# A change to a kernel

A Trainium2 kernel in Tile. Each change is traced through the code before it is run; then its result is given, and at the end why.

## The inputs

From the reference program:

~~~python
D_MODEL = 1024
BATCH = 1
SEQ = 256
DEPTH = 2
N_META = 16
BLOCK_Q = 128
HEAD_DIM = 128
FOX_HEADS = 4
SB_HEADS = 4
FOX_WIDTH = FOX_HEADS * HEAD_DIM
SB_WIDTH = SB_HEADS * HEAD_DIM
LRU_WIDTH = 512
LRU_BLOCKS = 8
LRU_BLOCK_DIM = LRU_WIDTH // LRU_BLOCKS
LRU_C = 8.0
CONV_WIDTH = 4
N_BRANCH = 3
D_FF = 2816
N_EXPERTS = 8
TOP_K = 2
D_FF_EXPERT = 3584
N_DENSE = (DEPTH + 1) // 2
N_MOE = DEPTH // 2
RMS_EPS = 1e-6
NEG = -1e30
SPLIT_SIZES = (3 * FOX_WIDTH, FOX_HEADS, 3 * SB_WIDTH, LRU_WIDTH, LRU_WIDTH, N_BRANCH * D_MODEL)
IN_COLS = 3 * FOX_WIDTH + FOX_HEADS + 3 * SB_WIDTH + 2 * LRU_WIDTH + N_BRANCH * D_MODEL
kernel_name = 'hybrid_fox_stickbreak_rglru_moe'
_drawn_inputs = setup_inputs
def setup_inputs(seed: int = 0) -> dict:
    key = jax.random.key(seed)
    ks = iter(jax.random.split(key, 40))
    f32 = jnp.float32
    def nrm(shape, scale):
        return jax.random.normal(next(ks), shape, f32) * scale
    u = jax.random.uniform(next(ks), (DEPTH, LRU_WIDTH), f32, 0.9, 0.999)
    a_base = u ** (1.0 / LRU_C)
    lru_lambda = jnp.log(a_base) - jnp.log1p(-a_base)
    return {
        'x': nrm((BATCH, SEQ, D_MODEL), 1.0),
        'meta_tokens': nrm((N_META, D_MODEL), 1.0),
        'g_mix': 1.0 + nrm((DEPTH, D_MODEL), 0.02),
        'w_in': nrm((DEPTH, D_MODEL, IN_COLS), D_MODEL ** -0.5),
        'b_forget': 3.0 + nrm((DEPTH, FOX_HEADS), 0.5),
        'b_gate': nrm((DEPTH, N_BRANCH * D_MODEL), 0.02),
        'conv_w': nrm((DEPTH, CONV_WIDTH, LRU_WIDTH), CONV_WIDTH ** -0.5),
        'conv_b': nrm((DEPTH, LRU_WIDTH), 0.02),
        'lru_wa': nrm((DEPTH, LRU_BLOCKS, LRU_BLOCK_DIM, LRU_BLOCK_DIM), LRU_BLOCK_DIM ** -0.5),
        'lru_ba': nrm((DEPTH, LRU_WIDTH), 0.02),
        'lru_wx': nrm((DEPTH, LRU_BLOCKS, LRU_BLOCK_DIM, LRU_BLOCK_DIM), LRU_BLOCK_DIM ** -0.5),
        'lru_bx': nrm((DEPTH, LRU_WIDTH), 0.02),
        'lru_lambda': lru_lambda,
        'w_fox_o': nrm((DEPTH, FOX_WIDTH, D_MODEL), FOX_WIDTH ** -0.5),
        'w_sb_o': nrm((DEPTH, SB_WIDTH, D_MODEL), SB_WIDTH ** -0.5),
        'w_lru_o': nrm((DEPTH, LRU_WIDTH, D_MODEL), LRU_WIDTH ** -0.5),
        'w_out': nrm((DEPTH, D_MODEL, D_MODEL), D_MODEL ** -0.5),
        'g_ffn': 1.0 + nrm((DEPTH, D_MODEL), 0.02),
        'ffn_w_gate': nrm((N_DENSE, D_MODEL, D_FF), D_MODEL ** -0.5),
        'ffn_w_up': nrm((N_DENSE, D_MODEL, D_FF), D_MODEL ** -0.5),
        'ffn_w_down': nrm((N_DENSE, D_FF, D_MODEL), D_FF ** -0.5),
        'router_w': nrm((N_MOE, D_MODEL, N_EXPERTS), D_MODEL ** -0.5),
        'moe_w_gate': nrm((N_MOE, N_EXPERTS, D_MODEL, D_FF_EXPERT), D_MODEL ** -0.5),
        'moe_w_up': nrm((N_MOE, N_EXPERTS, D_MODEL, D_FF_EXPERT), D_MODEL ** -0.5),
        'moe_w_down': nrm((N_MOE, N_EXPERTS, D_FF_EXPERT, D_MODEL), D_FF_EXPERT ** -0.5),
        'g_final': 1.0 + nrm((D_MODEL,), 0.02),
    }
def setup_inputs(seed=0):
    import zlib
    import numpy as np
    out = dict(_drawn_inputs(seed))
    spreads = {}
    factors = {'b_gate': 2.87, 'lru_ba': 12.923, 'lru_bx': 7.556, 'g_final': 7.935}
    for name, (base, spread) in spreads.items():
        noise = np.random.default_rng([zlib.crc32(name.encode()), seed]).standard_normal(out[name].shape)
        drawn = base * np.exp(spread * noise) if base else spread * noise
        out[name] = __import__('jax').numpy.asarray(drawn.astype(out[name].dtype))
    for name, factor in factors.items():
        out[name] = (out[name] * factor).astype(out[name].dtype)
    return out
~~~

## The kernel

This version passes the check below. Parts that the changes do not touch are left out, as marked.

~~~python
import math
from contextlib import ExitStack
import concourse.bass as bass
import concourse.tile as tile
from concourse import mybir
F32 = mybir.dt.float32
F32R = mybir.dt.float32r
BF16 = mybir.dt.bfloat16
I32 = mybir.dt.int32
AF = mybir.ActivationFunctionType
OP = mybir.AluOpType
AX = mybir.AxisListType
PSUM = bass.MemoryType.PSUM
P = 128
D = 1024
KD = D // P
N_META = 16
SEQ = 256
T = N_META + SEQ
DEPTH = 2
HEADS = 4
LT = 4
CONV = 4
FT = 22
NEXP = 8
FE = 3584
FJ = FE // 512
EPS = 1e-6
NEG = -1e30
QSCALE = 128 ** -0.5
UNIT = 2048
HALF = 1024
DENSE_UNITS = 109
EXP_UNITS = 42
UNITS = DENSE_UNITS + NEXP * EXP_UNITS
def expert_order():
    seq = []
    for e0 in range(0, NEXP, 2):
        steps = [("gu", e, j) for e in (e0, e0 + 1) for j in range(FJ)]
        for i, (_, e, j) in enumerate(steps):
            seq.append(("gu", e, j))
            if i:
                seq.append(("d",) + steps[i - 1][1:])
        seq.append(("d",) + steps[-1][1:])
    return seq
_PCOLS = [
# ... lines 47 to 50 left out
POFF = {}
# ... lines 52 to 55 left out
PCOLS = _o
QT = ((0, 16, 416), (16, 128, 272), (144, 128, 0))
class Stream:
    def __init__(self, nc, w, raws, hl, nhl, first, last):
        self.nc, self.w = nc, w
        self.ring = list(raws)
        self.at = 0
        self.hl, self.nhl = hl, nhl
        self.next_dma, self.end = first, last
        self.next_hi = self.next_lo = 2 * first
        self.cur = 2 * first - 1
        self.units, self.halves = {}, {}
        self.pos = 0
    def more(self, *makers):
        n = len(makers)
        self.ring = self.ring[self.at:] + self.ring[:self.at] + list(makers)
        self.at = len(self.ring) - n
        for _ in range(n):
            self.dma()
    def dma(self, halves=False):
        if self.next_dma >= self.end:
            return
        t = self.ring[self.at]()
        self.at = (self.at + 1) % len(self.ring)
        if halves:
            for i in range(2):
                self.nc.sync.dma_start(t[:, i * HALF:(i + 1) * HALF], self.w[self.next_dma][:, i * HALF:(i + 1) * HALF])
        else:
            self.nc.sync.dma_start(t, self.w[self.next_dma])
        self.units[self.next_dma] = t
        self.next_dma += 1
    def high(self):
        h = self.next_hi
        u, s = divmod(h, 2)
        src = self.units[u][:, s * HALF:(s + 1) * HALF]
        hi = self.hl.tile([P, HALF], F32R, name="whi", bufs=self.nhl + 1)
        self.nc.scalar.activation(hi, src, AF.Copy)
        self.halves[h] = [hi, src]
        self.next_hi += 1
    def low(self):
        h = self.next_lo
        hi, src = self.halves[h]
        lo = self.hl.tile([P, HALF], F32R, name="wlo", bufs=self.nhl)
        self.nc.vector.tensor_tensor(lo, src, hi.bitcast(F32), op=OP.subtract)
        self.halves[h] = (hi, lo)
        self.next_lo += 1
        if h % 2:
            del self.units[h // 2]
            self.dma()
    def ahead(self, n):
        while self.next_hi < min(self.cur + n + 1, 2 * self.end):
            self.high()
        while self.next_lo < min(self.cur + n, 2 * self.end):
            self.low()
    def block(self, width):
        if self.pos % HALF == 0:
            self.halves.pop(self.cur, None)
            self.cur += 1
            self.ahead(self.nhl)
        o = self.pos % HALF
        self.pos += width
        hi, lo = self.halves[self.cur]
        return hi[:, o:o + width], lo[:, o:o + width]
def build(tc, nc, A, out, dbg=None):
    ctx = ExitStack()
    with ctx:
        ctx.enter_context(tc.manual_schedule())
        _build(ctx, tc, nc, A, out, dbg or {})
def _build(ctx, tc, nc, A, out, dbg):
    V, S, G, PE = nc.vector, nc.scalar, nc.gpsimd, nc.tensor
    w = A["w"]
    NRAW, NHL, NRAWB, NRAWC = 5, 4, 4, 0
    def units_of(pool, n):
        return [lambda: pool.tile([P, UNIT], F32, name="raw")] * n
    const = ctx.enter_context(tc.tile_pool(name="const", bufs=1))
    rawp = ctx.enter_context(tc.tile_pool(name="rawp", bufs=NRAW))
    hlp = ctx.enter_context(tc.tile_pool(name="hlp", bufs=NHL))
    psum = ctx.enter_context(tc.tile_pool(name="psum", bufs=1, space=PSUM))
    dense = ExitStack()
    late = ctx.enter_context(tc.tile_pool(name="late", bufs=1, side="right"))
    def late_tile(nm):
        return late.tile([P, KD, T], F32R, name=nm)
    def late_unit(nm):
        return lambda: late_tile(nm).rearrange("p c t -> p (c t)")[:, :UNIT].bitcast(F32)
    dn = dense.enter_context(tc.tile_pool(name="dn", bufs=1, side="right"))
    BANKS = {"acc": 3, "s": 2, "t": 2, "o": 1}
    turn = [0, ("acc", "s", "t", "acc", "s", "t", "acc")]
    def wide():
        turn[0] += 1
        return bank(turn[1][turn[0] % len(turn[1])])
    def bank(tag):
        return psum.tile([P, 512], F32, name=tag, bufs=BANKS[tag])
    par = const.tile([P, PCOLS], F32, name="par")
    S.dma_start(par, A["par"])
    hA = dn.tile([P, KD, T], F32, name="hT")
    hT = [hA[:, c, :] for c in range(KD)]
    hsrc = A["hT"].rearrange("p (c t) -> p c t", c=KD)
    nc.sync.dma_start(hA[:, 0:2, :], hsrc[:, 0:2, :])
    st = Stream(nc, w, units_of(rawp, NRAW), hlp, NHL, 0, dbg.get("units", UNITS))
    st.dma(True)
    for c in range(2, KD, 2):
        nc.sync.dma_start(hA[:, c:c + 2, :], hsrc[:, c:c + 2, :])
    for _ in range(NRAW - 1):
        st.dma()
    def pp(name, layer, n, j=0):
        o, c = POFF[name]
        per = c // DEPTH
        return par[:, o + layer * per + j:o + layer * per + j + n]
    ones = const.tile([P, P], F32, name="ones")
    G.memset(ones, 1.0)
    onesr = const.tile([P, P], F32R, name="onesr")
    G.tensor_copy(onesr, ones)
    eps = const.tile([P, 1], F32, name="eps")
    G.memset(eps, EPS)
    warm = const.tile([P, 1], F32, name="warm")
    S.activation(warm, eps, AF.Square)
    ident = const.tile([P, P], F32, name="ident")
    G.memset(ident, 0.0)
    G.affine_select(ident, ident, pattern=[[-1, P]], compare_op=OP.not_equal, fill=1.0, base=0,
                    channel_multiplier=1)
    def mm3(ps, wh, wl, xh, xl, start, stop):
        PE.matmul(ps, lhsT=wh, rhs=xh, start=start, stop=False)
        PE.matmul(ps, lhsT=wh, rhs=xl, start=False, stop=False)
        PE.matmul(ps, lhsT=wl, rhs=xh, start=False, stop=stop)
    def split_to(hi, lo, src):
        S.activation(hi, src, AF.Copy)
        V.tensor_tensor(lo, src, hi.bitcast(F32), op=OP.subtract)
    def log1p_a(x, a, b):
        V.tensor_scalar(a, x, 2.0, None, op0=OP.add)
        V.reciprocal(a, a)
        V.tensor_tensor(a, x, a, op=OP.mult)
        V.tensor_tensor(b, a, a, op=OP.mult)
    def log1p_b(a, b, c, ks=(15, 13, 11, 9, 7, 5, 3, 1)):
        for k in ks:
            if k == 15:
                V.tensor_scalar(c, b, 1.0 / 17, None, op0=OP.mult)
            V.scalar_tensor_tensor(c, c, 1.0 / k, b if k > 1 else a, op0=OP.add, op1=OP.mult)
            if k == 1:
                V.tensor_scalar(c, c, 2.0, None, op0=OP.mult)
    lo_, lc = POFF["lam"]
    c8 = const.tile([P, 2, lc], F32, name="c8")
    def softplus_steps():
        lam = par[:, lo_:lo_ + lc]
        tm = [const.tile([P, lc], F32, name=f"sp{i}") for i in range(4)]
# ... lines 200 to 211 left out
    class Norm:
        def __init__(self, g, layer):
            self.g, self.layer = g, layer
            self.ps = bank("o")
            self.sq = {}
            self.h, self.l = [], []
            self.xs = [late_tile("xh"), late_tile("xl")]
        def split(self, c):
            g = pp(self.g, self.layer, 1, c)
            a, b = (x[:, c, :] for x in self.xs)
            S.activation(a, hT[c], AF.Copy, scale=g)
            V.scalar_tensor_tensor(b, hT[c], g, a.bitcast(F32), op0=OP.mult, op1=OP.subtract)
            self.h.append(a)
            self.l.append(b)
        def square(self, c, last=False):
            sq = dn.tile([P, T], F32, name="sq", bufs=2)
            S.activation(sq, hT[c], AF.Square)
            self.sq[c] = [sq]
            if not last:
                sh = dn.tile([P, T], F32R, name="sqh", bufs=2)
                sl = dn.tile([P, T], F32R, name="sql", bufs=2)
                split_to(sh, sl, sq)
                self.sq[c] = [sh, sl]
        def sums(self, c):
            q = self.sq.pop(c)
            for i, x in enumerate(q):
                PE.matmul(self.ps[:, :T], lhsT=ones if len(q) == 1 else onesr, rhs=x, start=c == 0 and i == 0,
                          stop=c == KD - 1 and i == len(q) - 1)
        def rstd(self):
            r = dn.tile([P, T], F32, name="rstd", bufs=2)
            S.activation(r, self.ps[:, :T], AF.Sqrt, bias=eps, scale=1.0 / D)
            V.reciprocal(r, r)
            return r
    def gemm(x, n, a, kn, t0=0):
        for k in range(kn):
            wh, wl = st.block(P)
            mm3(a[:, :n], wh, wl, x.h[k][:, t0:t0 + n], x.l[k][:, t0:t0 + n], k == 0, k == kn - 1)
        return a
    class Pair:
        def __init__(self, h, l):
            self.h, self.l = h, l
    def mixer(layer, nm, head_start, tile_done):
        q0 = 0 if layer == 0 else N_META
        NQ = T - q0
        qts = [q for q in QT if q[0] >= q0]
        mxa, mx = ExitStack(), ExitStack()
        with mxa:
            wa = mxa.enter_context(tc.tile_pool(name=f"mixa{layer}", bufs=2, side="right"))
            wk = mx.enter_context(tc.tile_pool(name=f"mix{layer}", bufs=2, side="right"))
            lw = wk.tile([P, 2 * LT * P], F32, name="lw", bufs=1)
            S.dma_start(lw, A["lruw"][layer])
            one_row = wk.tile([P, T], F32, name="one_row", bufs=1)
            G.memset(one_row, 1.0)
            maskF = wk.tile([P, 432], F32, name="maskF", bufs=1)
            maskS = wk.tile([P, 432], F32, name="maskS", bufs=1)
# ... lines 267 to 277 left out
            def take(**need):
                while any(free[k] < n for k, n in need.items()):
                    yield
                for k, n in need.items():
                    free[k] -= n
            def give(**had):
                for k, n in had.items():
                    free[k] += n
            def tick():
                while ready and len(active) < 4:
                    active.append(ready.pop(0))
                for g in list(active):
                    try:
                        next(g)
                    except StopIteration:
                        active.remove(g)
            def col_tile(t0):
                return gemm(nm, T - t0, bank("acc"), KD, t0)
            wfg = wk.tile([P, KD, HEADS], F32, name="wfg", bufs=1)
            cT = wk.tile([HEADS, T], F32, name="cT", bufs=1)
            ct = wk.tile([P, 3, HEADS], F32, name="ct", bufs=1)
            V.tensor_tensor(wfg, pp("wf", layer, 32).rearrange("p (k h) -> p k h", h=HEADS),
                            pp("g_mix", layer, 8)[:, :, None].to_broadcast([P, KD, HEADS]), op=OP.mult)
            def forget():
                yield
                f = bank("t")
                for k in range(KD):
                    PE.matmul(f[:HEADS, :T], lhsT=wfg[:, k, :], rhs=hT[k], start=k == 0, stop=k == KD - 1)
                yield
                fa = wk.tile([P, LT, T], F32, name="lr", bufs=1)
# ... lines 308 to 321 left out
                p = bank("t")
                for i, (t0, nq, c0) in enumerate(QT):
                    if t0 >= q0:
                        PE.matmul(p[:nq, i * HEADS:(i + 1) * HEADS], lhsT=cT[:, t0:t0 + nq],
                                  rhs=ident[:HEADS, :HEADS], start=True, stop=True)
                for i, (t0, nq, c0) in enumerate(QT):
                    if t0 >= q0:
                        V.tensor_copy(ct[:nq, i, :], p[:nq, i * HEADS:(i + 1) * HEADS])
                decay.append(True)
            def head(kind, h, q, k, v, aoh, aol):
                fox = kind == "fox"
# ... lines 333 to 345 left out
                vn = wk.tile([P, 3 * P], F32, name="vn", bufs=3)
# ... lines 347 to 352 left out
                p = wk.tile([P, 432], F32, name="p")
                if fox:
                    mp = bank("t")
                    PE.matmul(mp[:, :T], lhsT=ident[:HEADS, h:h + 1].to_broadcast([HEADS, P]), rhs=cT, start=True, stop=True)
                    mc = wk.tile([P, 432], F32, name="z")
# ... lines 358 to 361 left out
                    red = wk.tile([P, 8], F32, name="red")
# ... lines 363 to 386 left out
                else:
                    z = wk.tile([P, 432], F32, name="z")
# ... lines 389 to 423 left out
                t1 = wk.tile([P, 384], F32, name="t1")
                t0_ = wk.tile([16, T], F32, name="t0")
# ... lines 426 to 435 left out
            def lru(xp, xg, dst):
                u = wk.tile([P, LT, T], F32, name="lu", bufs=1)
# ... lines 438 to 443 left out
                r = wk.tile([P, LT, T], F32, name="lr", bufs=1)
                gi = wk.tile([P, LT, T + CONV - 1], F32, name="lx", bufs=1)[:, :, :T]
                sg = wk.tile([P, LT, T], F32, name="lsg", bufs=1)
# ... lines 447 to 490 left out
            def ao_tiles(nm_):
                return [(wa.tile([P, T], F32R, name=f"{nm_}h{h}", bufs=1), wa.tile([P, T], F32R, name=f"{nm_}l{h}", bufs=1))
                        for h in range(HEADS)]
# ... lines 494 to 497 left out
            def attention(kind):
                nonlocal rstd
                held = []
                def evac(a, n_, h, kv):
                    t = wk.tile([P, T], F32, name=n_, bufs=3)
                    if n_ == "q":
                        V.scalar_tensor_tensor(t[:, :NQ], a[:, :NQ], QSCALE, rstd[:, q0:], op0=OP.mult, op1=OP.mult)
                    else:
                        V.tensor_tensor(t if kind == "fox" else t[:, ::-1], a[:, :T], rstd, op=OP.mult)
                    kv.append(t)
                    if n_ == "v":
                        ready.append(head(kind, h, *kv, *ao[kind][h]))
                for h in range(HEADS):
                    kv = []
                    for n_ in ("q", "k", "v"):
                        t0 = q0 if n_ == "q" else 0
                        a = gemm(nm, T - t0, bank("acc") if rstd is not None else wide(), KD, t0)
                        held.append((a, n_, h, kv))
                        if rstd is None:
                            rstd = head_start(len(held) - 1)
                            if rstd is not None:
                                ready.append(forget())
                        if rstd is not None:
                            for x in held:
                                evac(*x)
# ... lines 523 to 525 left out
            if layer == 0:
                ready.append(softplus_steps())
            attention("sb")
            xp = wk.tile([P, LT, CONV - 1 + T], F32, name="lx", bufs=1)
            xg = wk.tile([P, LT, T], F32, name="lxg", bufs=1)
# ... lines 531 to 535 left out
            for c in range(LT):
                a = col_tile(q0)
                V.tensor_tensor(xg[:, c, :NQ], a[:, :NQ], rstd[:, q0:], op=OP.mult)
                if c == 0:
                    ready.append(lru(xp, xg, ao["lru"]))
                tick()
            mg = [wa.tile([P, T], F32, name=f"mg{c}", bufs=1) for c in range(KD)]
            mp_ = Pair([], [])
            def merged(c, step):
                if step == 0:
                    b_, i_ = ("fox", "sb")[c // HEADS], c % HEADS
                    mp_.h.append(wa.tile([P, T], F32R, name=f"{b_}h{i_}", bufs=1))
                    mp_.l.append(wa.tile([P, T], F32R, name=f"{b_}l{i_}", bufs=1))
                    S.activation(mp_.h[c][:, :NQ], mg[c][:, :NQ], AF.Copy)
                else:
                    V.tensor_tensor(mp_.l[c][:, :NQ], mg[c][:, :NQ], mp_.h[c][:, :NQ].bitcast(F32), op=OP.subtract)
            for bi, b in enumerate(("fox", "sb", "lru")):
# ... lines 553 to 558 left out
                src = Pair([x[0] for x in ao[b]], [x[1] for x in ao[b]])
                acc = wide if b == "lru" else (lambda: bank("acc"))
                for c in range(KD):
                    a = gemm(nm, NQ, acc(), KD, q0)
                    if layer == 1 and bi == 2 and c == KD - 1:
                        st.more(late_unit("xh"), late_unit("xl"))
                    g = wa.tile([P, T], F32, name="g")
                    V.tensor_tensor(g[:, :NQ], a[:, :NQ], rstd[:, q0:], op=OP.mult)
                    if bi == 2 and c:
                        merged(c - 1, 0)
                    tick()
                    y = gemm(src, NQ, acc(), HEADS)
                    S.activation(g[:, :NQ], g[:, :NQ], AF.Sigmoid, bias=pp("b_gate", layer, 1, bi * KD + c))
                    if bi == 2 and c:
                        merged(c - 1, 1)
                    if bi == 0:
                        V.tensor_tensor(mg[c][:, :NQ], y[:, :NQ], g[:, :NQ], op=OP.mult)
                    else:
                        V.tensor_tensor(g[:, :NQ], y[:, :NQ], g[:, :NQ], op=OP.mult)
                        V.tensor_tensor(mg[c][:, :NQ], mg[c][:, :NQ], g[:, :NQ], op=OP.add)
            if layer == 1:
                st.more(late_unit("lt"))
            merged(KD - 1, 0)
            merged(KD - 1, 1)
# ... lines 583 to 586 left out
    def norm_steps(nm):
        def done(c):
            if c:
                nm.split(c - 1)
                nm.square(c - 1)
            if c > 1:
                nm.sums(c - 2)
            if c == KD - 1:
                nm.split(c)
                nm.square(c, last=True)
        def finish(i=0):
            nm.sums(KD - 2)
            nm.sums(KD - 1)
            return nm.rstd()
        return done, finish
    def ffn(nm, head_start, tile_done):
        fx = ExitStack()
        with fx:
            wk = fx.enter_context(tc.tile_pool(name="ffn", bufs=2, side="right"))
            hid = Pair([], [])
            rstd = None
            held = None
            def hidden(step):
                if held is None:
                    return
                f, s = held
                if step == 0:
                    hid.h.append(wk.tile([P, T], F32R, name=f"hh{f}", bufs=1))
                    hid.l.append(wk.tile([P, T], F32R, name=f"hl{f}", bufs=1))
                    S.activation(hid.h[f], s, AF.Copy)
                else:
                    V.tensor_tensor(hid.l[f], s, hid.h[f].bitcast(F32), op=OP.subtract)
            for f in range(FT):
                g_ = gemm(nm, T, wide(), KD)
                if rstd is None:
                    rstd = head_start()
                g = wk.tile([P, T], F32, name="g")
                s = wk.tile([P, T], F32, name="s")
# ... lines 625 to 633 left out
            for c in range(KD):
                a = gemm(hid, T, wide(), FT)
                g = wk.tile([P, T], F32, name="g")
                V.tensor_tensor(g, a[:, :T], rstd, op=OP.mult)
# ... lines 638 to 640 left out
    n0.split(0)
    st.high()
    st.low()
    for c in range(1, KD):
        n0.split(c)
    def first_sums(i):
        if i < 4:
            n0.square(2 * i)
            n0.square(2 * i + 1)
        if i:
            n0.sums(2 * i - 2)
            n0.sums(2 * i - 1)
        return n0.rstd() if i == 4 else None
    n1 = None
    def mk(name, layer):
        hold = {}
        def done(c):
            if c == 0:
                hold["n"] = Norm(name, layer)
                hold["s"] = norm_steps(hold["n"])
            hold["s"][0](c)
        return hold, done
    em = {}
    def before_last():
        rb = ctx.enter_context(tc.tile_pool(name="rawb", bufs=NRAWB))
        me = em["pool"] = ctx.enter_context(tc.tile_pool(name="moe_early", bufs=1))
        em["rawb"] = rb
        st.more(*units_of(rb, NRAWB))
        em["nh"] = me.tile([P, 2, D], F32R, name="nh")
        em["nl"] = me.tile([P, 2, D], F32R, name="nl")
        em["acc"] = [[me.tile([P, 512], F32, name=f"hacc{t}{d}") for d in range(2)] for t in range(2)]
        em["sqs"] = me.tile([P, 256], F32, name="sqs")
        em["ssq8"] = me.tile([P, 2, 4], F32, name="ssq8")
        tri = me.tile([P, P], BF16, name="tri")
        oneb = me.tile([P, P], BF16, name="oneb")
        lower = me.tile([P, NEXP, NEXP], F32, name="lower")
        slots = me.tile([P, P], F32, name="slots")
        G.affine_select(tri, ones, pattern=[[1, P]], compare_op=OP.is_gt, fill=0.0, base=0, channel_multiplier=-1)
        G.tensor_copy(oneb, ones)
        G.affine_select(lower, ones[:, :64].rearrange("p (a b) -> p a b", a=NEXP), pattern=[[1, NEXP], [-1, NEXP]],
                        compare_op=OP.is_gt, fill=0.0, base=0, channel_multiplier=0)
        G.iota(slots, pattern=[[1, P]], base=0, channel_multiplier=0, allow_small_or_imprecise_dtypes=True)
        for k_, v_ in (("tri", tri), ("oneb", oneb), ("lower", lower), ("slots", slots)):
            em[k_] = v_
        rg = em["rg"] = me.tile([P, KD, NEXP], F32, name="rg")
        o, c = POFF["router"]
        V.tensor_tensor(rg, par[:, o:o + c].rearrange("p (k e) -> p k e", e=NEXP),
                        pp("g_ffn", 1, 8)[:, :, None].to_broadcast([P, KD, NEXP]), op=OP.mult)
        turn[1] = ("acc", "s")
    def by_tokens(c):
        if c == 0:
            em["lg"] = [bank("t") for _ in range(2)]
        if c % 2 == 0:
            em["tp"] = bank("o")
        p = em["tp"].rearrange("p (t c f) -> p t c f", t=2, c=2)
        for t in range(2):
            tok = hT[c][:, N_META + t * P:N_META + (t + 1) * P]
            PE.matmul(em["lg"][t][:, :NEXP], lhsT=tok, rhs=em["rg"][:, c, :], start=c == 0, stop=c == KD - 1)
            PE.transpose(p[:, t, c % 2, :], tok, ident)
        if c % 2:
            d = slice((c - 1) * P, (c + 1) * P)
            split_to(em["nh"][:, :, d], em["nl"][:, :, d], em["tp"].rearrange("p (t f) -> p t f", t=2))
            for t in range(2):
                a = part(t, c)
                G.tensor_tensor(a, em["nh"][:, t, d].bitcast(F32), em["nl"][:, t, d].bitcast(F32), op=OP.add)
    def part(t, c):
        return em["acc"][t][c // 4][:, (c // 2 % 2) * 256:(c // 2 % 2 + 1) * 256]
    def squares(c):
        for t in range(2):
            S.activation(em["sqs"], part(t, c), AF.Square, accum_out=em["ssq8"][:, t, c // 2:c // 2 + 1])
    def last_done(c):
        if c:
            by_tokens(c - 1)
            if c > 3 and c % 2 == 0:
                squares(c - 3)
        if c == KD - 1:
            squares(c - 2)
            by_tokens(c)
            squares(c)
    h1, d1 = mk("g_ffn", 0)
    mixer(0, n0, first_sums, d1)
    if dbg.get("stop") != "mix0":
        h2, d2 = mk("g_mix", 1)
        ffn(h1["n"], h1["s"][1], d2)
    if not dbg.get("stop"):
        mixer(1, h2["n"], h2["s"][1], last_done)
    if dbg.get("dump"):
        for c in range(KD):
            nc.sync.dma_start(out[:, c * T:(c + 1) * T], hT[c])
        dense.close()
        return
    dense.close()
    mo = ctx.enter_context(tc.tile_pool(name="moe", bufs=2))
    NH, NL, acc = em["nh"], em["nl"], em["acc"]
    tri, oneb, lower, slots = em["tri"], em["oneb"], em["lower"], em["slots"]
    def one(shape, dt, nm):
        return mo.tile(shape, dt, name=nm, bufs=1)
    more = []
    if NRAWC:
        more = units_of(ctx.enter_context(tc.tile_pool(name="rawc", bufs=NRAWC)), NRAWC)
        st.more(*more)
    L = one([P, 2, NEXP], F32, "L")
    for t in range(2):
        V.tensor_copy(L[:, t, :], em["lg"][t][:, :NEXP])
    big = [P, 2, NEXP, NEXP]
    gt, eq = one(big, F32, "gt"), one(big, F32, "eq")
    Lj = L[:, :, None, :].to_broadcast(big)
    Le = L[:, :, :, None].to_broadcast(big)
    V.tensor_tensor(gt, Lj, Le, op=OP.is_gt)
    V.tensor_tensor(eq, Lj, Le, op=OP.is_equal)
    V.tensor_tensor(eq, eq, lower[:, None].to_broadcast(big), op=OP.mult)
    V.tensor_tensor(gt, gt, eq, op=OP.add)
    sel = one([P, 2, NEXP], F32, "sel")
    selb = one([P, 2, NEXP], BF16, "selb")
    V.tensor_reduce(sel, gt, axis=AX.X, op=OP.add)
    V.tensor_scalar(selb, sel, 2.0, None, op0=OP.is_lt)
    V.tensor_scalar(sel, sel, 2.0, None, op0=OP.is_lt)
    pp_ = bank("o")
    PE.matmul(pp_[:, 0:8], lhsT=tri, rhs=selb[:, 0, :], start=True, stop=True)
    PE.matmul(pp_[:, 8:16], lhsT=oneb, rhs=selb[:, 0, :], start=True, stop=False)
    PE.matmul(pp_[:, 8:16], lhsT=tri, rhs=selb[:, 1, :], start=False, stop=True)
    PE.matmul(pp_[:, 16:24], lhsT=oneb, rhs=selb[:, 0, :], start=True, stop=False)
    PE.matmul(pp_[:, 16:24], lhsT=oneb, rhs=selb[:, 1, :], start=False, stop=True)
    pos = one([P, 2, NEXP], F32, "pos")
    V.scalar_tensor_tensor(pos, pp_[:, :16].rearrange("p (t e) -> p t e", t=2), 1.0, sel, op0=OP.add, op1=OP.mult)
    V.tensor_scalar(pos, pos, -1.0, None, op0=OP.add)
    OH = {}
    def onehot(pair):
        OH[pair] = [mo.tile([P, 2, P], F32R, name=f"oh{t}", bufs=2) for t in range(2)]
        for i in range(2):
            for t in range(2):
                e = 2 * pair + i
                V.tensor_scalar(OH[pair][t][:, i, :], slots, pos[:, t, e:e + 1], None, op0=OP.is_equal)
    xgh = one([P, KD, 2 * P], F32R, "xgh")
    xgl = one([P, KD, 2 * P], F32R, "xgl")
    def gather(pair, c2, tag):
        p = bank(tag)
        for c in range(2):
            cc = 2 * c2 + c
            for i, src in enumerate((NH, NL)):
                for t in range(2):
                    PE.matmul(p[:, c * 256:(c + 1) * 256], lhsT=src[:, t, cc * P:(cc + 1) * P],
                              rhs=OH[pair][t], start=i + t == 0, stop=i + t == 2)
        for c in range(2):
            cc = 2 * c2 + c
            g = pp("g_ffn", 1, 1, cc)
            S.activation(xgh[:, cc, :], p[:, c * 256:(c + 1) * 256], AF.Copy, scale=g)
        for c in range(2):
            cc = 2 * c2 + c
            g = pp("g_ffn", 1, 1, cc)
            V.scalar_tensor_tensor(xgl[:, cc, :], p[:, c * 256:(c + 1) * 256], g, xgh[:, cc, :].bitcast(F32),
                                   op0=OP.mult, op1=OP.subtract)
    ssq = one([P, 2], F32, "ssq")
    comb = one([P, 2, NEXP], F32, "comb")
    mx_ = one([P, 2], F32, "mx")
    rs = one([P, NEXP], F32, "rs")
    cnt = one([P, 1], F32, "cnt")
    cnti = one([P, 1], I32, "cnti")
    V.tensor_reduce(cnt, pp_[:, 16:24], axis=AX.X, op=OP.max)
    onehot(0)
    V.tensor_reduce(ssq, em["ssq8"], axis=AX.X, op=OP.add)
    S.activation(ssq, ssq, AF.Sqrt, bias=eps, scale=1.0 / D)
    V.reciprocal(ssq, ssq)
    for c2 in range(4):
        gather(0, c2, ("acc", "s")[c2 % 2])
    V.tensor_copy(cnti, cnt)
    def token_weights():
        for t in range(2):
            V.tensor_scalar(L[:, t, :], L[:, t, :], ssq[:, t:t + 1], None, op0=OP.mult)
        V.tensor_reduce(mx_, L, axis=AX.X, op=OP.max)
        V.tensor_tensor(comb, L, mx_[:, :, None].to_broadcast([P, 2, NEXP]), op=OP.subtract)
        S.activation(comb, comb, AF.Exp)
        V.tensor_tensor(comb, comb, sel, op=OP.mult)
        V.tensor_reduce(mx_, comb, axis=AX.X, op=OP.add)
        V.reciprocal(mx_, mx_)
        V.tensor_tensor(comb, comb, mx_[:, :, None].to_broadcast([P, 2, NEXP]), op=OP.mult)
    def slot_rms(pair):
        p = bank("o")
        for i in range(2):
            for t in range(2):
                PE.matmul(p[:, i:i + 1], lhsT=OH[pair][t][:, i, :].bitcast(F32), rhs=ssq[:, t:t + 1], start=t == 0, stop=t == 1)
        V.tensor_copy(rs[:, 2 * pair:2 * pair + 2], p[:, :2])
    def transpose_h(h, dst):
        p = bank("acc")
        for b in range(4):
            PE.transpose(p[:, b * P:(b + 1) * P], h[:, b * P:(b + 1) * P], ident)
        split_to(dst[0], dst[1], p)
    def slots_by_token(e, oht):
        p = bank("o")
        for t in range(2):
            PE.transpose(p[:, t * P:(t + 1) * P], OH[e // 2][t][:, e % 2, :].bitcast(F32), ident)
        S.activation(oht, p[:, :256], AF.Copy)
    def scatter(e, oht, yh, yl, t, d, tag="o"):
        p = bank(tag)
        cs = slice(d * 512, (d + 1) * 512)
        PE.matmul(p, lhsT=oht[:, t * P:(t + 1) * P], rhs=yh[:, cs], start=True, stop=False)
        PE.matmul(p, lhsT=oht[:, t * P:(t + 1) * P], rhs=yl[:, cs], start=False, stop=True)
        V.scalar_tensor_tensor(acc[t][d], p, comb[:, t, e:e + 1], acc[t][d], op0=OP.mult, op1=OP.add)
    def experts(st, first):
        hid, dn_, oht = {}, {}, {}
        pending = []
        if not first:
            onehot(0)
            for c2 in range(4):
                gather(0, c2, ("acc", "s")[c2 % 2])
        slot_rms(0)
        def hidden(e, j):
            if (e, j) in hid and hid[e, j][2] is not None:
                h = hid[e, j][2]
                hid[e, j][2] = None
                transpose_h(h, hid[e, j])
        last = None
        for n, (kind, e, j) in enumerate(expert_order()):
            so = (e % 2) * P
            ev = slice(e, e + 1)
            if kind == "gu":
                gu = []
                for m in range(2):
                    a = bank(("acc", "s")[m])
                    for k in range(KD):
                        if k == 4 and m == 0 and pending:
                            pending.pop(0)()
                        if k == 0 and m == 1 and last:
                            hidden(*last)
                        if k == 4 and m == 1 and pending:
                            pending.pop(0)()
                        wh, wl = st.block(512)
                        mm3(a, xgh[:, k, so:so + P], xgl[:, k, so:so + P], wh, wl, k == 0, k == KD - 1)
                    gu.append(a)
                s = mo.tile([P, 512], F32, name="es")
                S.activation(s, gu[0], AF.Silu, scale=rs[:, ev])
                V.scalar_tensor_tensor(s, gu[1], rs[:, ev], s, op0=OP.mult, op1=OP.mult)
                hid[e, j] = [mo.tile([P, 512], F32R, name="eh"), mo.tile([P, 512], F32R, name="el"), s]
                last = (e, j)
                if first and n == 0:
                    token_weights()
                if first and n == 5:
                    load_count()
                if e % 2 and j == FJ - 2 and e + 1 < NEXP:
                    onehot(e // 2 + 1)
                continue
            if e % 2 and j == FJ - 1:
                hidden(e, j)
                if e + 1 < NEXP:
                    for c2 in range(4):
                        gather(e // 2 + 1, c2, ("s", "acc")[c2 % 2])
                    slot_rms(e // 2 + 1)
            if j == 0:
                dn_[e] = [bank("t"), bank("t")]
                oht[e] = mo.tile([P, 2 * P], F32R, name="oht", bufs=1)
                pending.append(lambda e=e: slots_by_token(e, oht[e]))
            hh, hl, _ = hid.pop((e, j))
            for k in range(4):
                for a in dn_[e]:
                    wh, wl = st.block(512)
                    mm3(a, hh[:, k * P:(k + 1) * P], hl[:, k * P:(k + 1) * P], wh, wl, j == k == 0,
                        j == FJ - 1 and k == 3)
            if j == FJ - 1:
                yh = mo.tile([P, D], F32R, name="yh", bufs=1)
                yl = mo.tile([P, D], F32R, name="yl", bufs=1)
                for i, a in enumerate(dn_[e]):
                    split_to(yh[:, i * 512:(i + 1) * 512], yl[:, i * 512:(i + 1) * 512], a)
                if e == NEXP - 1:
                    S.activation(mx_, ssq, AF.Sqrt)
                tags = ("o", "acc", "acc", "acc") if e == NEXP - 1 else ("o",) * 4
                for i in range(4):
                    pending.append(lambda e=e, yh=yh, yl=yl, t=i // 2, d=i % 2, g=tags[i]:
                                   scatter(e, oht[e], yh, yl, t, d, g))
        while pending:
            pending.pop(0)()
    gfin = [None, None]
    def g_final():
        o = POFF["g_final"][0]
        for d in range(2):
            gfin[d] = bank("s")
            for c in range(4):
                PE.matmul(gfin[d][:, c * P:(c + 1) * P], lhsT=par[:, o + 4 * d + c:o + 4 * d + c + 1].to_broadcast([P, P]),
                          rhs=ident, start=True, stop=True)
    loaded = []
    def load_count():
        loaded.append(nc.values_load(cnti[0:1, 0:1], min_val=0, max_val=SEQ,
                                     skip_runtime_bounds_check_because="a count of at most SEQ tokens"))
    experts(st, True)
    most = loaded[0]
    with tc.If(most > P):
        V.tensor_scalar(pos, pos, -float(P), None, op0=OP.add)
        ring = units_of(rawp, NRAW) + units_of(em["rawb"], NRAWB) + [late_unit(n) for n in ("xh", "xl", "lt")] + more
        again = Stream(nc, w, ring, hlp, NHL, DENSE_UNITS, UNITS)
        for _ in ring:
            again.dma()
        experts(again, False)
    g_final()
    scratch = mo.tile([P, 512], F32, name="es")
    s4 = one([P, 2, 2], F32, "s4")
    for t in range(2):
        for d in range(2):
            S.activation(scratch, acc[t][d], AF.Square, accum_out=s4[:, t, d:d + 1])
    for t in range(2):
        V.tensor_tensor(ssq[:, t:t + 1], s4[:, t, 0:1], s4[:, t, 1:2], op=OP.add)
        S.activation(ssq[:, t:t + 1], ssq[:, t:t + 1], AF.Sqrt, bias=eps, scale=1.0 / D)
        V.reciprocal(ssq[:, t:t + 1], ssq[:, t:t + 1])
        for d in range(2):
            cs = slice(d * 512, (d + 1) * 512)
            V.scalar_tensor_tensor(acc[t][d], acc[t][d], ssq[:, t:t + 1], gfin[d], op0=OP.mult, op1=OP.mult)
            nc.sync.dma_start(out[t * P:(t + 1) * P, cs], acc[t][d])
def lay_out(inp, units=UNITS):
    import numpy as np
# ... lines 948 to 952 left out
    def put(name, a):
        o, c = POFF[name]
        par[:a.shape[0], o:o + c] = a
    def feat(a):
        a = a.reshape(DEPTH, -1, P)
        return a.reshape(-1, P).T
# ... lines 959 to 969 left out
    put("g_final", x["g_final"].reshape(KD, P).T)
    put("router", x["router_w"][0].reshape(KD, P, NEXP).transpose(1, 0, 2).reshape(P, -1))
    lruw = np.zeros((DEPTH, P, 2, LT, P), f32)
    for i, n in enumerate(("lru_wa", "lru_wx")):
        for b in range(2):
            lruw[:, b * 64:(b + 1) * 64, i, :, b * 64:(b + 1) * 64] = \
# ... lines 976 to 979 left out
    def emit(blk):
        u, o = pos
        if u < units:
            n = blk.shape[1]
            w[u, :, o:o + n] = blk
        pos[1] += blk.shape[1]
        if pos[1] == UNIT:
            pos[0] += 1
            pos[1] = 0
    def cols(m, c0, width=P):
        for k in range(m.shape[0] // P):
            emit(m[k * P:(k + 1) * P, c0:c0 + width])
    base = {"fox": 0, "sb": 1540}
    for layer in range(DEPTH):
        wi = x["w_in"][layer]
        for b in ("fox", "sb", "lru"):
            if b == "lru":
                for c in range(2 * LT):
                    cols(wi, 3076 + c * P)
            else:
                for hd in range(HEADS):
                    for j in range(3):
# ... lines 1002 to 1015 left out
    if units > DENSE_UNITS:
        for kind, e, j in expert_order():
            if kind == "gu":
                cols(x["moe_w_gate"][0, e], j * 512, 512)
                cols(x["moe_w_up"][0, e], j * 512, 512)
            else:
                for k in range(4 * j, 4 * j + 4):
                    emit(x["moe_w_down"][0, e, k * P:(k + 1) * P])
        assert pos == [UNITS, 0], pos
    return {"w": w, "hT": hT, "par": par, "lruw": lruw}
def kernel(**inputs):
    import numpy as np
    import concourse.bacc as bacc
    from concourse.bass_utils import run_bass_kernel_spmd
    arrays = lay_out(inputs)
    nc = bacc.Bacc("TRN2", target_bir_lowering=False, num_devices=1)
    A = {k: nc.dram_tensor(k, a.shape, mybir.dt.from_np(a.dtype), kind="ExternalInput").ap() for k, a in arrays.items()}
    o = nc.dram_tensor("out", (SEQ, D), F32, kind="ExternalOutput").ap()
    with tile.TileContext(nc) as tc:
        build(tc, nc, A, o)
    r = run_bass_kernel_spmd(nc, [arrays], core_ids=[0])
    return r.results[0]["out"].reshape(1, SEQ, D)
~~~

## The check

Each version is built for the chip and then run in the instruction-level simulator with its race detector on. The run must end, and the outputs must be finite and agree with the reference within bounds. A version can fail by a data race, a semaphore race, a deadlock, NaN or inf, wrong values, a read of memory that it has not written, or a refusal by the build. The simulator fills memory that was never written with NaN and refuses most reads of bytes that still belong to an earlier tile. Tile gives a tile its slot at its first write; tiles of one tag take their slots in the order in which the code first writes them, while other ready work may be reordered; a deadlock over slots is found when the kernel is built.

## Change 1, to the kernel above

~~~diff
--- before.py
+++ after.py
@@ -124,7 +124,7 @@
 def _build(ctx, tc, nc, A, out, dbg):
     V, S, G, PE = nc.vector, nc.scalar, nc.gpsimd, nc.tensor
     w = A["w"]
-    NRAW, NHL, NRAWB, NRAWC = 5, 4, 4, 0
+    NRAW, NHL, NRAWB, NRAWC = 5, 4, 4, 2
     def units_of(pool, n):
         return [lambda: pool.tile([P, UNIT], F32, name="raw")] * n
     const = ctx.enter_context(tc.tile_pool(name="const", bufs=1))
@@ -161,9 +161,9 @@
         o, c = POFF[name]
         per = c // DEPTH
         return par[:, o + layer * per + j:o + layer * per + j + n]
-    ones = const.tile([P, P], F32, name="ones")
+    ones = dn.tile([P, P], F32, name="ones")
     G.memset(ones, 1.0)
-    onesr = const.tile([P, P], F32R, name="onesr")
+    onesr = dn.tile([P, P], F32R, name="onesr")
     G.tensor_copy(onesr, ones)
     eps = const.tile([P, 1], F32, name="eps")
     G.memset(eps, EPS)
@@ -669,7 +669,7 @@
         em["nh"] = me.tile([P, 2, D], F32R, name="nh")
         em["nl"] = me.tile([P, 2, D], F32R, name="nl")
         em["acc"] = [[me.tile([P, 512], F32, name=f"hacc{t}{d}") for d in range(2)] for t in range(2)]
-        em["sqs"] = me.tile([P, 256], F32, name="sqs")
+        em["sqs"] = dn.tile([P, 256], F32, name="sqs")
         em["ssq8"] = me.tile([P, 2, 4], F32, name="ssq8")
         tri = me.tile([P, P], BF16, name="tri")
         oneb = me.tile([P, P], BF16, name="oneb")
@@ -682,7 +682,7 @@
         G.iota(slots, pattern=[[1, P]], base=0, channel_multiplier=0, allow_small_or_imprecise_dtypes=True)
         for k_, v_ in (("tri", tri), ("oneb", oneb), ("lower", lower), ("slots", slots)):
             em[k_] = v_
-        rg = em["rg"] = me.tile([P, KD, NEXP], F32, name="rg")
+        rg = em["rg"] = dn.tile([P, KD, NEXP], F32, name="rg")
         o, c = POFF["router"]
         V.tensor_tensor(rg, par[:, o:o + c].rearrange("p (k e) -> p k e", e=NEXP),
                         pp("g_ffn", 1, 8)[:, :, None].to_broadcast([P, KD, NEXP]), op=OP.mult)
@@ -730,20 +730,19 @@
         dense.close()
         return
     dense.close()
-    mo = ctx.enter_context(tc.tile_pool(name="moe", bufs=2))
+    mo = ctx.enter_context(tc.tile_pool(name="moe", bufs=1))
     NH, NL, acc = em["nh"], em["nl"], em["acc"]
     tri, oneb, lower, slots = em["tri"], em["oneb"], em["lower"], em["slots"]
     def one(shape, dt, nm):
         return mo.tile(shape, dt, name=nm, bufs=1)
-    more = []
-    if NRAWC:
-        more = units_of(ctx.enter_context(tc.tile_pool(name="rawc", bufs=NRAWC)), NRAWC)
-        st.more(*more)
+    more = units_of(ctx.enter_context(tc.tile_pool(name="rawc", bufs=NRAWC)), NRAWC)
+    st.more(*more)
     L = one([P, 2, NEXP], F32, "L")
     for t in range(2):
         V.tensor_copy(L[:, t, :], em["lg"][t][:, :NEXP])
     big = [P, 2, NEXP, NEXP]
-    gt, eq = one(big, F32, "gt"), one(big, F32, "eq")
+    gt, eq = (mo.tile([P, 512], F32, name="es")[:, i * P:(i + 1) * P].rearrange("p (t a b) -> p t a b", t=2, a=NEXP)
+              for i in range(2))
     Lj = L[:, :, None, :].to_broadcast(big)
     Le = L[:, :, :, None].to_broadcast(big)
     V.tensor_tensor(gt, Lj, Le, op=OP.is_gt)
@@ -766,7 +765,7 @@
     V.tensor_scalar(pos, pos, -1.0, None, op0=OP.add)
     OH = {}
     def onehot(pair):
-        OH[pair] = [mo.tile([P, 2, P], F32R, name=f"oh{t}", bufs=2) for t in range(2)]
+        OH[pair] = [mo.tile([P, 2, P], F32R, name=f"oh{t}") for t in range(2)]
         for i in range(2):
             for t in range(2):
                 e = 2 * pair + i
@@ -830,11 +829,13 @@
         for t in range(2):
             PE.transpose(p[:, t * P:(t + 1) * P], OH[e // 2][t][:, e % 2, :].bitcast(F32), ident)
         S.activation(oht, p[:, :256], AF.Copy)
-    def scatter(e, oht, yh, yl, t, d, tag="o"):
+    def split_y(ys, y):
+        ys += [mo.tile([P, 512], F32R, name=n) for n in ("yh", "yl")]
+        split_to(*ys, y)
+    def scatter(e, oht, ys, t, d, tag="o"):
         p = bank(tag)
-        cs = slice(d * 512, (d + 1) * 512)
-        PE.matmul(p, lhsT=oht[:, t * P:(t + 1) * P], rhs=yh[:, cs], start=True, stop=False)
-        PE.matmul(p, lhsT=oht[:, t * P:(t + 1) * P], rhs=yl[:, cs], start=False, stop=True)
+        for i in range(2):
+            PE.matmul(p, lhsT=oht[:, t * P:(t + 1) * P], rhs=ys[i], start=i == 0, stop=i == 1)
         V.scalar_tensor_tensor(acc[t][d], p, comb[:, t, e:e + 1], acc[t][d], op0=OP.mult, op1=OP.add)
     def experts(st, first):
         hid, dn_, oht = {}, {}, {}
@@ -858,12 +859,10 @@
                 for m in range(2):
                     a = bank(("acc", "s")[m])
                     for k in range(KD):
-                        if k == 4 and m == 0 and pending:
+                        if k in (3, 6) and pending:
                             pending.pop(0)()
                         if k == 0 and m == 1 and last:
                             hidden(*last)
-                        if k == 4 and m == 1 and pending:
-                            pending.pop(0)()
                         wh, wl = st.block(512)
                         mm3(a, xgh[:, k, so:so + P], xgl[:, k, so:so + P], wh, wl, k == 0, k == KD - 1)
                     gu.append(a)
@@ -896,16 +895,18 @@
                     mm3(a, hh[:, k * P:(k + 1) * P], hl[:, k * P:(k + 1) * P], wh, wl, j == k == 0,
                         j == FJ - 1 and k == 3)
             if j == FJ - 1:
-                yh = mo.tile([P, D], F32R, name="yh", bufs=1)
-                yl = mo.tile([P, D], F32R, name="yl", bufs=1)
-                for i, a in enumerate(dn_[e]):
-                    split_to(yh[:, i * 512:(i + 1) * 512], yl[:, i * 512:(i + 1) * 512], a)
-                if e == NEXP - 1:
+                fin = e == NEXP - 1
+                if fin:
                     S.activation(mx_, ssq, AF.Sqrt)
-                tags = ("o", "acc", "acc", "acc") if e == NEXP - 1 else ("o",) * 4
-                for i in range(4):
-                    pending.append(lambda e=e, yh=yh, yl=yl, t=i // 2, d=i % 2, g=tags[i]:
-                                   scatter(e, oht[e], yh, yl, t, d, g))
+                tags = ("o", "acc", "acc", "acc") if fin else ("o",) * 4
+                for d in range(2):
+                    ys = []
+                    if d == 0:
+                        split_y(ys, dn_[e][d])
+                    else:
+                        pending.append(lambda ys=ys, y=dn_[e][d]: split_y(ys, y))
+                    for t in range(2):
+                        pending.append(lambda e=e, ys=ys, t=t, d=d, g=tags[2 * d + t]: scatter(e, oht[e], ys, t, d, g))
         while pending:
             pending.pop(0)()
     gfin = [None, None]
~~~

### Trace

1. The hunks in order.
- `NRAWC` 0 to 2: pool `rawc` gets two [128, 2048] fp32 slots.
- `ones`, `onesr` move from `const` to `dn`.
- `em["sqs"]` moves from `me` to `dn`.
- `em["rg"]` moves from `me` to `dn`.
- Pool `moe` default bufs 2 to 1: touches every tag without its own `bufs` (`es`, `eh`, `el`, and the new ones).
- `more` is always built, `st.more(*more)` always called.
- `gt`, `eq` become views of tiles named "es", columns 0:128 and 128:256.
- `oh0`, `oh1` drop `bufs=2`, so they take the pool's 1.
- New `split_y` with [128, 512] tiles `yh`, `yl`; `scatter` takes `ys`.
- Pending pops move to k = 3 and 6 for both m.
- End of expert: d = 0 split at once, d = 1 split deferred; five pending items.

2. `ones`, `onesr`, `sqs`, `rg` in `dn`. Is any read after `dense.close()`? `ones` is read in `Norm.sums` and in `before_last` (`tri`, `oneb`, `lower`). `onesr` is read in `sums`. `sqs` is written in `squares`, `rg` is read in `by_tokens`, both through `last_done` inside `mixer(1, ...)`. The printed MoE part uses `tri`, `oneb`, `ident`, `eps`, and none of the four moved tiles. The call of `before_last` is in left-out lines (and head, lru are partly left out). All of these belong to the mixer, which runs before `dense.close()`. The lifetimes in the printed lines hold. `dn` is a right-side pool with the mixer pools opened after it, and it grows by 512 + 512 + 1024 + 256 = 2304 bytes per partition. The dense total cannot be formed from the printed lines.

3. `rawc`. `st.more` rotates the ring, appends two makers and issues two DMAs, each into a fresh slot of a pool with `bufs=2`. The ring becomes 5 + 4 + 3 + 2 = 14 makers. In the `If` branch the ring adds `more` too, and `again.dma()` runs once per maker. Each maker owns one slot, so the slot counts match. Space: +16 KiB for `rawc`. The savings in `mo` are `es`, `eh`, `el` 2 KiB each (6), `oh0`, `oh1` 1 KiB each (2), `yh`, `yl` from 4 to 2 KiB each (4), and `gt`, `eq` 0.5 KiB each (1): 13 KiB. `const` and `me` give back 2.25 KiB. Net growth is about 0.75 KiB in the MoE phase; the full sum is not formable.

4. `gt` and `eq`. The line is a generator: `mo.tile([P, 512], F32, name="es")[:, i * P:(i + 1) * P]... for i in range(2)`. The `mo.tile` call sits inside the generator's element expression, so it is evaluated once for i = 0 and once for i = 1. That yields two distinct tiles, A (`gt`, columns 0:128) and B (`eq`, columns 128:256), both of tag "es". The shape is right: 2 × 8 × 8 = 128 columns. No `bufs` is passed, so the tag takes the pool's value, now `bufs=1`. One slot exists for the two tiles.

5. Can A and B live in one slot in turn? The VectorE lines in order:
- `V.tensor_tensor(gt, Lj, Le, op=OP.is_gt)`: first write of A, which takes the only "es" slot.
- `V.tensor_tensor(eq, Lj, Le, op=OP.is_equal)`: first write of B, which needs a slot of "es". The slot frees only when A is released, after all of A's accessors.
- `V.tensor_tensor(eq, eq, lower..., op=OP.mult)`: reads and writes B.
- `V.tensor_tensor(gt, gt, eq, op=OP.add)`: reads A and B in one instruction, writes A.
- `V.tensor_reduce(sel, gt, ...)`: last read of A.

A's release waits on the add. The add reads B, so it waits on B's first write. B's first write waits on A's release. Swapping the order of the first writes is excluded, since tiles of one tag are first written in code order, and it would not help: the add needs both tiles live at once. The cycle holds on every schedule, outside the `If`, and the disjoint column ranges do not matter because the slot goes to a whole tile. This is a deadlock over slots, found at build.

6. `es`, `eh`, `el` at one slot in `experts`. The order runs gu0, gu1, d0, gu2, d1, and so on. `s` of step n is read by `hidden(*last)` at m = 1, k = 0 of gu n+1, before the next `S.activation(s, ...)`, so one `es` slot serves. `eh` of step n is first written by that same `hidden` call. `eh0` is written in gu1 and read in d0; `eh1` is written in gu2, after d0. At the pair's end, `eh(e,5)` is written in gu(e,6) and read in d(e,5), then `hidden(e, j)` writes `eh(e,6)` at the head of d(e,6). The next pair's `hidden(*last)` finds `hid` popped and does nothing. One slot suffices here.

7. `oh0`, `oh1` at one slot. `onehot(e // 2 + 1)` is issued at odd e, gu j = 5. The old pair's last reader is `slots_by_token(e)`, queued at d(e,0), which comes after gu(e,1). For odd e the queue runs as follows: d(e-1,6) follows gu(e,0) and queues five items; gu(e,1) pops four; d(e,0) appends the transposes; gu(e,2) pops the last scatter and then `slots_by_token(e)`. That is well before j = 5. The `slot_rms` and `gather` reads came earlier still. No cycle arises on this tag.

8. `oht` (bufs=1) and the `t` banks. For odd e, the four pops in gu(e,1) are scatter(0,0), scatter(1,0), the deferred `split_y`, and scatter(0,1). So both `t` banks of e-1 are read before d(e,0) first writes new ones. For even e+1, gu(e+1,0) and gu(e+1,1) give eight pops, enough for five. The fifth scatter of e-1 precedes `slots_by_token(e)` in the queue, so the old `oht` is finished before the new first write.

9. `yh`, `yl` at one slot. The d = 0 pair is read by two scatters that stand before the deferred split in `pending`; `ys` is filled by `+=` in place before its scatters run. The previous expert's last scatter is popped long before the next d(·,6). The `tags[2 * d + t]` index runs 0 to 3. The operands stay F32R from SBUF, with 512 output columns and `start=i == 0`. This part is consistent.

10. Weighing. Steps 2, 3 and 6 to 9 close on printed lines, apart from a space total that cannot be formed and grows by little. Step 5 is certain: two tiles of tag "es" are needed by one instruction while the tag has one slot. The build is expected to stop on this slot deadlock before any simulation. A refusal for space is the only possible earlier fault and ranks below it.

Verdict before the run: it deadlocks (chance of passing: 3 in 100).

### Result

The version deadlocked.

~~~text
DeadlockException: Deadlock detected!
Tile es_8808 (needed by I-8810, InstTensorTensor from kernel.py::749) is waiting for a slot of tag 'es' (without tag= or offset=, a tile's tag is its name) of pool 'moe' (bufs=1); all of that tag's slots are held by es_8807.
Tile raw_8909 (needed by I-8910, InstDMACopy from kernel.py::84) is waiting for a slot of tag 'raw' (without tag= or offset=, a tile's tag is its name) of pool 'rawp' (bufs=5); all of that tag's slots are held by raw_8110, raw_8185, raw_8259, raw_8328, raw_8708.
If the tiles on a line above must be live at the same time, raise bufs= for their tag or give some of them another tag.
  line 1035, in kernel: with tile.TileContext(nc) as tc:
~~~

## Trying a fix

Step 5 found this: `gt` is es_8807, which holds the one slot of 'es' in pool 'moe' (bufs=1), and `eq` is es_8808, needed by I-8810. The rawp line follows from the stalled queues. A repair must supply one shared tile; a second slot would cost space.

~~~diff
--- before.py
+++ after.py
@@ -742,5 +742,6 @@
         V.tensor_copy(L[:, t, :], em["lg"][t][:, :NEXP])
     big = [P, 2, NEXP, NEXP]
-    gt, eq = (mo.tile([P, 512], F32, name="es")[:, i * P:(i + 1) * P].rearrange("p (t a b) -> p t a b", t=2, a=NEXP)
+    ge = mo.tile([P, 512], F32, name="es")
+    gt, eq = (ge[:, i * P:(i + 1) * P].rearrange("p (t a b) -> p t a b", t=2, a=NEXP)
               for i in range(2))
     Lj = L[:, :, None, :].to_broadcast(big)
~~~

Both views now lie in one tile, in disjoint columns 0:128 and 128:256, so the add needs only one slot, and `tensor_reduce` ends its use before `experts` writes the next `es`. The patch adds no tile and no space. What remains is a fault the deadlock hid, in the single-slot tags or in the second pass under `If`; steps 6 to 9 of the trace find none, so a pass is likely. Chance of passing: 90 in 100.

The patched version passed the check.

The run confirms that one shared tile ends the deadlock and that the version as a whole, the rest of the change included, passes; it was not run on a chip. The patch cures the fault and gives up no part of the change. The sentence that a repair must supply one shared tile was too strict: separate tags for `gt` and `eq`, as before the change, or a second slot for `es`, would also end this deadlock, but would take back a saving. No hunk was tested alone.

## Why change 1 failed

The deciding rule is that a slot goes to a whole tile and frees only after the last access to it, so one instruction that needs two tiles of one tag needs two slots. It follows from how Tile gives slots, and the message adds that a tile's tag is its name.

Before the change `gt` and `eq` came from `one(big, F32, ...)` under names of their own, so each had its own tag and slot.

On a chip. The build stops while the instructions are being ordered, so no program exists and nothing reaches a chip.

The trace in hindsight. Steps 4 and 5 decided it. Step 2 rested on left-out lines for the call of `before_last`; the patched version keeps those moves and passes, which settles it. Step 3's space doubt is settled the same way. Step 8 miscounts in one phrase: an expert queues four scatters and one deferred split, so its "fifth scatter" is the fourth scatter and the fifth item of the queue; the order that the step draws from it holds. The trace named no second fault, and the run shows none: the one-slot tags of steps 6 to 9, `eh` and `el` among them, stand unchanged in the patched version.

To carry over. When tiles are renamed to share a tag, or a pool's `bufs` is lowered, count how often each `tile()` call is evaluated, inside generators too, and compare the tiles of one tag that must be live at the same time, such as two that one instruction needs, with the tag's slots.
